# A change to a kernel

A Trainium2 kernel in Tile. Each change is traced through the code before it is run; then its result is given, and at the end why.

## The inputs

From the reference program:

~~~python
D_MODEL = 2048
BATCH = 1
SEQ = 256
DEPTH = 1
HEAD_DIM = 128
NSA_HEADS = 8
NSA_KV_HEADS = 2
CMP_LEN = 32
CMP_STRIDE = 16
CMP_HIDDEN = 2 * HEAD_DIM
SEL_BLOCK = 64
SEL_TOP_N = 16
NSA_WINDOW = 512
NSA_Q_CHUNK = 64
SWA_HEADS = 8
SWA_KV_HEADS = 2
SWA_WINDOW = 128
MOBA_HEADS = 8
MOBA_KV_HEADS = 2
MOBA_BLOCK = 256
MOBA_TOP_K = 3
MOBA_Q_CHUNK = 16
BAND_BLOCK = 128
N_BUCKETS = 32
BUCKET_MAX_DIST = 128
TOTAL_HEADS = NSA_HEADS + SWA_HEADS + MOBA_HEADS
N_BRANCHES = 3
MIX_WIDTH = NSA_HEADS * HEAD_DIM
D_FF = 4 * D_MODEL
RMS_EPS = 1e-6
NEG_INF = -1e30
FORCE_SCORE = 1e30
TINY = 1e-30
SPLIT_POINTS = tuple(int(v) for v in np.cumsum(SPLIT_SIZES)[:-1])
D_IN = sum(SPLIT_SIZES)
kernel_name = 'hybrid_nsa_swa_moba_block'
_drawn_inputs = setup_inputs
def setup_inputs(seed: int = 0) -> dict:
    key = jax.random.key(seed)
    ks = jax.random.split(key, 14)
    def nrm(k, shape, scale):
        return jax.random.normal(k, shape, jnp.float32) * scale
    out_scale = (2 * DEPTH) ** -0.5
    return {
        'x': nrm(ks[0], (BATCH, SEQ, D_MODEL), 1.0),
        'w_in': nrm(ks[1], (DEPTH, D_MODEL, D_IN), D_MODEL ** -0.5),
        'cmp_pos': nrm(ks[2], (DEPTH, 2, CMP_LEN, HEAD_DIM), 0.1),
        'cmp_w1': nrm(ks[3], (DEPTH, 2, CMP_LEN * HEAD_DIM, CMP_HIDDEN), (CMP_LEN * HEAD_DIM) ** -0.5),
        'cmp_w2': nrm(ks[4], (DEPTH, 2, CMP_HIDDEN, HEAD_DIM), CMP_HIDDEN ** -0.5),
        'swa_sinks': nrm(ks[5], (DEPTH, SWA_HEADS), 1.0),
        'w_branch': nrm(ks[6], (DEPTH, N_BRANCHES, MIX_WIDTH, D_MODEL), MIX_WIDTH ** -0.5),
        'w_out': nrm(ks[7], (DEPTH, D_MODEL, D_MODEL), D_MODEL ** -0.5 * out_scale),
        'w_mlp_in': nrm(ks[8], (DEPTH, D_MODEL, D_FF), D_MODEL ** -0.5),
        'w_mlp_out': nrm(ks[9], (DEPTH, D_FF, D_MODEL), D_FF ** -0.5 * out_scale),
        'norm_mix': 1.0 + nrm(ks[10], (DEPTH, D_MODEL), 0.02),
        'norm_mlp': 1.0 + nrm(ks[11], (DEPTH, D_MODEL), 0.02),
        'norm_final': 1.0 + nrm(ks[12], (D_MODEL,), 0.02),
        'rel_bias': nrm(ks[13], (N_BUCKETS, TOTAL_HEADS), 0.5),
    }
def setup_inputs(seed=0):
    import zlib
    import numpy as np
    out = dict(_drawn_inputs(seed))
    spreads = {}
    factors = {'cmp_pos': 5.363,
     'swa_sinks': 45.06,
     'norm_mix': 8.0,
     'norm_mlp': 10.901,
     'norm_final': 8.474}
    for name, (base, spread) in spreads.items():
        noise = np.random.default_rng([zlib.crc32(name.encode()), seed]).standard_normal(out[name].shape)
        drawn = base * np.exp(spread * noise) if base else spread * noise
        out[name] = jnp.asarray(drawn.astype(out[name].dtype))
    for name, factor in factors.items():
        out[name] = (out[name] * factor).astype(out[name].dtype)
    return out
~~~

## The kernel

This version passes the check below.

~~~python
from contextlib import ExitStack
import concourse.bass as bass
import concourse.tile as tile
from concourse import mybir
from concourse._compat import with_exitstack
from concourse.masks import make_identity
F32 = mybir.dt.float32
F32R = mybir.dt.float32r
AF = mybir.ActivationFunctionType
OP = mybir.AluOpType
AX = mybir.AxisListType
S = 256
D = 2048
KT = D // 128
FF = 8192
NEG = -1e30
TINY = 1e-30
EPS = 1e-6
SCALE = 128.0 ** -0.5
NB = 383
AHEAD = 3
RAWS = 4
AQ, AKC, AVC, AKS, AVS, AKW, AVW = 0, 1024, 1280, 1536, 1792, 2048, 2304
BQ, BK, BV = 2584, 3608, 3864
CQ, CK, CV = 4120, 5144, 5400
GATE = 5656
@with_exitstack
def hybrid_block(ctx: ExitStack, tc: tile.TileContext, x, w_in, cmp_pos, cmp_w1, cmp_w2, swa_sinks,
                 w_branch, w_out, w_mlp_in, w_mlp_out, norm_mix, norm_mlp, norm_final, rel_bias,
                 onehot, rmask, cmask, out):
    nc = tc.nc
    big = ctx.enter_context(tc.tile_pool(name="big", bufs=6))
    ring = ctx.enter_context(tc.tile_pool(name="ring", bufs=4))
    cst = ctx.enter_context(tc.tile_pool(name="cst", bufs=1))
    att = ctx.enter_context(tc.tile_pool(name="att", bufs=1))
    psum = ctx.enter_context(tc.tile_pool(name="psum", bufs=2, space=bass.MemoryType.PSUM))
    dram = ctx.enter_context(tc.tile_pool(name="dram", bufs=1, space=bass.MemoryType.DRAM))
    ctx.enter_context(tc.manual_schedule())
    def bigt(shape, dt, name):
        return big.tile(shape, dt, name=name, tag="big")
    def bank(name="bank"):
        return psum.tile([128, 512], F32, name=name, tag="at")
    def obank(name="obank"):
        return psum.tile([128, 512], F32, name=name, tag="o")
    def pair(name="pair"):
        return psum.tile([128, 2, 512], F32, name=name, tag="mm")
    steps = []
    tasks = []
    def add(src, a, b, mm, pre=None, post=None):
        steps.append((src, a, b, mm, pre, post))
    loaded = {}
    def load(j):
        src, a, b = steps[j][:3]
        loaded[j] = ring.tile([128, a, b], F32, name="raw", tag="raw", bufs=RAWS)
        nc.sync.dma_start(loaded[j], src)
    def fetch(j):
        if j not in loaded:
            load(j)
        raw = loaded.pop(j)
        a, b = steps[j][1:3]
        hi = ring.tile([128, a, b], F32R, name="hi", tag="hi")
        lo = ring.tile([128, a, b], F32R, name="lo", tag="lo")
        nc.scalar.activation(hi, raw, AF.Copy)
        nc.vector.tensor_tensor(lo, raw, hi.bitcast(F32), op=OP.subtract)
        return hi, lo
    def advance():
        while tasks:
            try:
                next(tasks[0][1])
                return
            except StopIteration:
                tasks.pop(0)
    def drain(name):
        while any(t[0] == name for t in tasks):
            advance()
    xt = bigt([128, 2, D], F32, "xt")
    def load_x(c0, c1):
        nc.sync.dma_start(xt[:, :, c0:c1], x[0, :, c0:c1].rearrange("(t p) d -> p t d", p=128))
    ident = cst.tile([128, 128], F32, name="ident")
    make_identity(nc, ident)
    mix_rows = att.tile([16, 128], F32, name="mix_rows", tag="Lc")
    nc.scalar.dma_start(mix_rows, norm_mix[0].rearrange("(a b) -> a b", b=128))
    rows = att.tile([80, 128], F32, name="rows", tag="P1l")
    nc.gpsimd.dma_start(rows[0:16, :], norm_mlp[0].rearrange("(a b) -> a b", b=128))
    nc.gpsimd.dma_start(rows[16:80, :], cmp_pos[0].rearrange("a l d -> (a l) d"))
    warm = cst.tile([128, 1], F32, name="warm")
    nc.vector.memset(warm, 0.0)
    nc.scalar.activation(warm, warm, AF.Exp)
    rb = cst.tile([32, 24], F32, name="rb")
    nc.gpsimd.dma_start(rb, rel_bias)
    oh = att.tile([32, NB], F32, name="oh", tag="P0")
    nc.gpsimd.dma_start(oh, onehot)
    rm = att.tile([24, NB], F32, name="rm", tag="hu")
    nc.gpsimd.dma_start(rm, rmask)
    cm = cst.tile([128, 2, 16], F32, name="cm")
    nc.gpsimd.dma_start(cm, cmask)
    sink = cst.tile([128, 8], F32, name="sink")
    nc.gpsimd.dma_start(sink, swa_sinks.to_broadcast([128, 8]))
    w2 = att.tile([128, 2, 2, 128], F32, name="w2", tag="P1")
    nc.gpsimd.dma_start(w2, cmp_w2[0].rearrange("s (a p) d -> p s a d", p=128))
    nhalf = cst.tile([128, 2], F32, name="nhalf")
    nc.vector.memset(nhalf, -0.5)
    ones = att.tile([128, 128], F32, name="ones", tag="Lc")
    nc.vector.memset(ones, 1.0)
    hm = cst.tile([128, 4], F32, name="hm")
    nc.vector.tensor_reduce(hm, ident.rearrange("p (h c) -> p h c", h=4), axis=AX.X, op=OP.add)
    part = cst.tile([128, 2, 4], F32, name="part")
    rs = cst.tile([128, 2], F32, name="rs")
    rsh = cst.tile([128, 2], F32, name="rsh")
    rbc = cst.tile([128, 256], F32, name="rbc")
    gains = cst.tile([128, 96], F32, name="gains")
    HT = [bigt([128, 8, 512], F32R, f"HT{i}") for i in range(2)]
    def split_scaled(tiles, k, src, g0):
        d = [tiles[(k + a) // 8][:, (k + a) % 8] for a in range(2)]
        g = [gains[:, g0 + k + a:g0 + k + a + 1] for a in range(2)]
        for a in range(2):
            nc.scalar.activation(d[a][:, 0:256], src[:, a], AF.Copy, scale=g[a])
        for a in range(2):
            nc.vector.scalar_tensor_tensor(d[a][:, 256:512], src[:, a], g[a], d[a][:, 0:256].bitcast(F32),
                                           op0=OP.mult, op1=OP.subtract)
    def gain_columns(src, c0, n):
        pc = obank("pc")
        nc.tensor.transpose(pc[:, 0:n], src, ident[0:n, 0:n])
        nc.vector.tensor_copy(gains[:, c0:c0 + n], pc[:, 0:n])
    def x_block(i):
        b = bank("xT").rearrange("p (a q) -> p a q", a=2)
        for a in range(2):
            k = 2 * i + a
            for tt in range(2):
                nc.tensor.transpose(b[:, a, tt * 128:(tt + 1) * 128], xt[:, tt, k * 128:(k + 1) * 128], ident)
        split_scaled(HT, 2 * i, b, 0)
    def first_norm():
        for _ in range(8):
            yield
        for c in range(4):
            for tt in range(2):
                squares(xt, tt, c)
            yield
        nc.vector.tensor_reduce(rs, part, axis=AX.X, op=OP.add)
        nc.vector.tensor_scalar(rs, rs, 1.0 / D, EPS, op0=OP.mult, op1=OP.add)
        nc.gpsimd.tensor_tensor(rs, rs, nhalf, op=OP.pow)
        nc.vector.tensor_scalar(rsh, rs, 0.5, None, op0=OP.mult)
        diag = att.tile([128, 2, 128], F32, name="diag", tag="L0")
        for tt in range(2):
            nc.vector.tensor_scalar(diag[:, tt], ident, rs[:, tt:tt + 1], None, op0=OP.mult)
        yield
        pr = obank("pr")
        nc.tensor.matmul(pr[:, 0:256], ones, diag.rearrange("p t q -> p (t q)"), start=True, stop=True)
        nc.vector.tensor_copy(rbc, pr[:, 0:256])
        yield
        gain_columns(rows, 16, 80)
    def bias_rows():
        pr = obank("pr")
        nc.tensor.matmul(pr[0:24, 0:NB], rb, oh, start=True, stop=True)
        nc.vector.tensor_tensor(rm, pr[0:24, 0:NB], rm, op=OP.add)
        yield
        nc.gpsimd.dma_start(scr[:, :, 0:NB], rm[:, None, :].to_broadcast([24, RB, NB]))
        load_master(0, 0)
        yield
    RB = 16
    scr = dram.tile([24, RB, 384], F32, name="scr")
    masters = {}
    def load_master(m, g):
        t = att.tile([128, 4, 256], F32, name="master")
        for a in range(128 // RB):
            nc.gpsimd.dma_start(
                t[a * RB:(a + 1) * RB],
                bass.AP(tensor=scr.tensor, offset=scr.offset + (m * 8 + g * 4) * RB * 384 + 127 - a * RB,
                        ap=[[383, RB], [RB * 384, 4], [1, 256]]))
        masters[m, g] = t
    def dmajor(w, c0, rhs, evac, kts=KT, pre=None, cuts=(0, 4, 8, 12, 16)):
        st = {}
        for k0, k1 in zip(cuts, cuts[1:]):
            src = w[k0 * 128:k1 * 128, c0:c0 + 256].rearrange("(k p) c -> p k c", p=128)
            def mm(hi, lo, k0=k0, k1=k1):
                if k0 == 0:
                    st["ps"] = pair()
                ps = st["ps"]
                for k in range(k1 - k0):
                    kt = k0 + k
                    r = rhs(kt)
                    for c in range(2):
                        cs = slice(c * 128, (c + 1) * 128)
                        if kt:
                            nc.tensor.matmul(ps[:, c, 0:256], lo[:, k, cs], r[:, 0:256],
                                             start=False, stop=False)
                        nc.tensor.matmul(ps[:, c, :], hi[:, k, cs], r, start=kt == 0, stop=kt == kts - 1)
                        if not kt:
                            nc.tensor.matmul(ps[:, c, 0:256], lo[:, k, cs], r[:, 0:256],
                                             start=False, stop=False)
            add(src, k1 - k0, 256, mm, pre if k0 == 0 else None,
                (lambda: evac(st["ps"])) if k1 == kts else None)
    def tmajor(w, c0, n, lhs, evac, kts=KT, kc=2, pre=None):
        st = {}
        for k0 in range(0, kts, kc):
            src = w[k0 * 128:(k0 + kc) * 128, c0:c0 + n].rearrange("(k p) c -> p k c", p=128)
            def mm(hi, lo, k0=k0):
                if k0 == 0:
                    st["ps"] = pair()
                ps = st["ps"]
                for k in range(kc):
                    kt = k0 + k
                    l = lhs(kt)
                    for tt in range(2):
                        o = ps[:, tt, 0:n]
                        lh = l[:, tt * 128:(tt + 1) * 128]
                        ll = l[:, 256 + tt * 128:256 + (tt + 1) * 128]
                        nc.tensor.matmul(o, lh, hi[:, k], start=kt == 0, stop=False)
                        nc.tensor.matmul(o, lh, lo[:, k], start=False, stop=False)
                        nc.tensor.matmul(o, ll, hi[:, k], start=False, stop=kt == kts - 1)
            add(src, kc, n, mm, pre if k0 == 0 else None,
                (lambda: evac(st["ps"])) if k0 + kc == kts else None)
    def hT(kt):
        return HT[kt // 8][:, kt % 8]
    def by_column(dst):
        nc.vector.tensor_tensor(dst, dst, rbc[:, None, :].to_broadcast([128, 2, 256]), op=OP.mult)
    def evac_d(dst, scaled=True):
        def f(ps):
            if scaled:
                drain("N")
            t = att.tile([128, 2, 256], F32, name="half")
            nc.scalar.activation(t, ps[:, :, 256:512], AF.Copy)
            nc.vector.tensor_tensor(dst, ps[:, :, 0:256], t, op=OP.add)
            if scaled:
                by_column(dst)
        return f
    def by_row(dst, ps, c0, n, func, scale):
        for tt in range(2):
            nc.scalar.activation(dst[:, tt], ps[:, tt, c0:c0 + n], func, scale=scale[:, tt:tt + 1])
    w = w_in[0]
    qT, kT, vt = {}, {}, {}
    def proj_q(m, c0, g):
        def pre():
            if g == 0:
                qT[m] = att.tile([128, 8, 256], F32, name="qT", bufs=2)
        def ev(ps):
            evac_d(qT[m][:, 2 * g:2 * g + 2])(ps)
        dmajor(w, c0 + g * 256, hT, ev, pre=pre)
    def proj_k(key, c0, scaled=True, **kw):
        def ev(ps):
            kT[key] = att.tile([128, 2, 256], F32, name="kv", tag="kv", bufs=4)
            evac_d(kT[key], scaled)(ps)
        dmajor(w, c0, hT, ev, **kw)
    def store_v(key, ps):
        v = vt[key] = att.tile([128, 2, 2, 256], F32R, name="vt", bufs=3)
        for tt in range(2):
            nc.scalar.activation(v[:, 0, tt], ps[:, tt, 0:256], AF.Copy, scale=rs[:, tt:tt + 1])
        for tt in range(2):
            nc.vector.scalar_tensor_tensor(v[:, 1, tt], ps[:, tt, 0:256], rs[:, tt:tt + 1],
                                           v[:, 0, tt].bitcast(F32), op0=OP.mult, op1=OP.subtract)
    def proj_v(key, c0):
        def ev(ps):
            store_v(key, ps)
        tmajor(w, c0, 256, hT, ev, kc=4)
    agate = cst.tile([128, 2, 24], F32, name="agate")
    def proj_vw():
        def ev(ps):
            store_v("w", ps)
            by_row(agate, ps, 256, 24, AF.Tanh, rsh)
            nc.vector.tensor_scalar(agate, agate, 1.0, 0.5, op0=OP.add, op1=OP.mult)
            tasks.append(("A", attn_a(0)))
            tasks.append(("A", attn_a(1)))
        tmajor(w, AVW, 280, hT, ev, kc=2)
    XF = {}
    craw = {}
    cps = {}
    kcT = cst.tile([128, 2, 32], F32, name="kcT")
    nc.vector.memset(kcT, 0.0)
    vcr = cst.tile([128, 2, 128], F32, name="vcr")
    fold = cst.tile([128, 32], F32, name="fold")
    nc.vector.tensor_reduce(fold, ident.rearrange("p (j c) -> p c j", j=4), axis=AX.X, op=OP.add)
    def build_blocks(s, key):
        if s == 0:
            XF["t"] = att.tile([128, 2, 32, 32], F32, name="xf", tag="qT", bufs=2)
            nc.vector.memset(XF["t"][:, :, :, 30:32], 0.0)
        xf = XF["t"][:, s]
        k = kT[key]
        by_column(k)
        for a in range(2):
            p = gains[:, 32 + s * 32 + a * 16:32 + s * 32 + (a + 1) * 16]
            for v in range(2):
                nc.vector.tensor_tensor(
                    xf[:, a * 16:(a + 1) * 16, v * 15:(v + 1) * 15],
                    k[:, v, a * 16:a * 16 + 240].rearrange("p (c b) -> p b c", b=16),
                    p[:, :, None].to_broadcast([128, 16, 15]), op=OP.add)
            yield
        yield
    def load_cmp(n):
        i, q = divmod(n, 4)
        if q == 0:
            craw[i] = bigt([128, 16, 256], F32, "craw")
        r0 = ((i % 2) * 16 + q * 4) * 128
        nc.sync.dma_start(craw[i][:, q * 4:(q + 1) * 4],
                          cmp_w1[0, i // 2, r0:r0 + 512, :].rearrange("(k p) c -> p k c", p=128))
    def compress(i):
        s, h = divmod(i, 2)
        if h == 0:
            drain("X%d" % s)
            cps[s] = obank("cps")
        ps = cps[s]
        for q in range(4):
            for j in range(4):
                nc.tensor.matmul(ps[j * 32:(j + 1) * 32, 0:256], XF["t"][:, s, h * 16 + q * 4 + j],
                                 craw[i][:, q * 4 + j], start=h == 0 and q == 0, stop=h == 1 and q == 3,
                                 skip_group_check=True)
        if h == 1:
            tasks.append(("C%d" % s, finish(s, ps)))
    def finish(s, ps):
        yield
        cs = att.tile([128, 256], F32, name="cs", tag="Lc")
        nc.vector.tensor_copy(cs, ps[:, 0:256])
        yield
        yield
        pt = bank("cT")
        u = pt[:, 0:60].rearrange("p (a c) -> p a c", a=2)
        for a in range(2):
            nc.tensor.matmul(u[:, a], cs[:, a * 128:(a + 1) * 128], fold[:, 0:30], start=True, stop=True)
        yield
        uu = att.tile([128, 2, 30], F32, name="uu")
        v = att.tile([128, 2, 30], F32, name="uv")
        nc.vector.tensor_copy(uu, u)
        nc.vector.tensor_tensor(v, uu, uu, op=OP.mult)
        nc.vector.tensor_tensor(v, v, uu, op=OP.mult)
        nc.vector.scalar_tensor_tensor(v, v, 0.044715, uu, op0=OP.mult, op1=OP.add)
        yield
        nc.scalar.activation(v, v, AF.Tanh, scale=0.7978845608028654)
        nc.vector.scalar_tensor_tensor(v, v, 1.0, uu, op0=OP.add, op1=OP.mult)
        if s == 0:
            nc.vector.tensor_scalar(uu, v, 0.5, None, op0=OP.mult)
            yield
            pk = bank("kc")
            for a in range(2):
                nc.tensor.matmul(pk[:, 0:30], w2[:, 0, a], uu[:, a], start=a == 0, stop=a == 1)
            yield
            nc.vector.tensor_copy(kcT[:, :, 0:15], pk[:, 0:30].rearrange("p (g c) -> p g c", g=2))
        else:
            gr = att.tile([128, 2, 2, 4, 32], F32, name="gr", tag="L1")
            nc.vector.memset(gr, 0.0)
            for a in range(2):
                for g in range(2):
                    nc.vector.tensor_scalar(gr[:, a, g, :, 0:15],
                                            v[:, a, None, g * 15:(g + 1) * 15].to_broadcast([128, 4, 15]),
                                            0.5, None, op0=OP.mult)
            yield
            pk = bank("vc")
            for g in range(2):
                for a in range(2):
                    nc.tensor.matmul(pk[:, g * 128:(g + 1) * 128], gr[:, a, g].rearrange("p h c -> p (h c)"),
                                     w2[:, 1, a], start=a == 0, stop=a == 1)
            yield
            nc.vector.tensor_copy(vcr, pk[:, 0:256].rearrange("p (g d) -> p g d", g=2))
        yield
    oT = {}
    def new_o(m):
        if m not in oT:
            oT[m] = bigt([128, 8, 512], F32R, "oT")
    def core(m, g, q, k, v, o, first, last, gate):
        M = masters[m, g]
        h0 = 4 * g
        qp = att.tile([128, 2, 4, 128], F32R, name="qp", tag="P0")
        kp = att.tile([128, 2, 256], F32R, name="kp", tag="P1")
        for p, src in ((kp, k[:, g]), (qp, q[:, h0:h0 + 4, 128:256])):
            nc.scalar.activation(p[:, 0], src, AF.Copy)
            nc.vector.tensor_tensor(p[:, 1], src, p[:, 0].bitcast(F32), op=OP.subtract)
        yield
        passes = ((0, 0), (0, 1), (1, 0))
        L1 = att.tile([128, 4, 256], F32, name="L1", tag="L1")
        L0 = att.tile([128, 4, 128], F32, name="L0", tag="L0")
        sb = []
        for i in range(2):
            b = bank("s1").rearrange("p (h k) -> p h k", h=2)
            for h in range(2):
                for n, (a, c) in enumerate(passes):
                    nc.tensor.matmul(b[:, h], qp[:, a, 2 * i + h], kp[:, c], start=n == 0, stop=n == 2)
            sb.append(b)
        yield
        for i in range(2):
            nc.vector.scalar_tensor_tensor(L1[:, 2 * i:2 * i + 2], sb[i], SCALE,
                                           M[:, 2 * i:2 * i + 2], op0=OP.mult, op1=OP.add)
        b = bank("s0").rearrange("p (h k) -> p h k", h=4)
        for h in range(4):
            nc.tensor.matmul(b[:, h], q[:, h0 + h, 0:128], k[:, g, 0:128], start=True, stop=True)
        yield
        nc.vector.scalar_tensor_tensor(L0, b, SCALE, M[:, :, 128:256], op0=OP.mult, op1=OP.add)
        if g == 0 and last:
            load_master(m, 1)
        nm = att.tile([128, 2, 4], F32, name="nm", bufs=2)
        nc.vector.tensor_reduce(nm[:, 1], L1, axis=AX.X, op=OP.max, negate=True)
        nc.vector.tensor_reduce(nm[:, 0], L0, axis=AX.X, op=OP.max, negate=True)
        sk = None
        if m == 1:
            sk = sink[:, None, h0:h0 + 4].to_broadcast([128, 2, 4])
            nc.vector.scalar_tensor_tensor(nm, sk, -1.0, nm, op0=OP.mult, op1=OP.min)
        yield
        sm = att.tile([128, 2, 4], F32, name="sm", bufs=2)
        for h in range(4):
            nc.scalar.activation(L1[:, h], L1[:, h], AF.Exp, bias=nm[:, 1, h:h + 1], accum_out=sm[:, 1, h:h + 1])
        yield
        for h in range(4):
            nc.scalar.activation(L0[:, h], L0[:, h], AF.Exp, bias=nm[:, 0, h:h + 1], accum_out=sm[:, 0, h:h + 1])
        if m == 1:
            es = att.tile([128, 2, 4], F32, name="es")
            nc.vector.tensor_tensor(es, nm, sk, op=OP.add)
            nc.scalar.activation(es, es, AF.Exp)
            nc.vector.tensor_tensor(sm, sm, es, op=OP.add)
        nc.vector.tensor_scalar(sm, sm, TINY, None, op0=OP.max)
        nc.vector.reciprocal(sm, sm)
        if gate is not None:
            nc.vector.tensor_tensor(sm, sm, gate, op=OP.mult)
        yield
        for h in range(4):
            nc.vector.tensor_scalar(L1[:, h], L1[:, h], sm[:, 1, h:h + 1], None, op0=OP.mult)
        for h in range(4):
            nc.vector.tensor_scalar(L0[:, h], L0[:, h], sm[:, 0, h:h + 1], None, op0=OP.mult)
        yield
        tb = []
        for i in range(2):
            b = bank("pt").rearrange("p (h k) -> p h k", h=4)
            for h in range(4):
                nc.tensor.transpose(b[:, h], L1[:, h, i * 128:(i + 1) * 128], ident)
            tb.append(b)
        yield
        P0 = [att.tile([128, 4, 256], F32R, name="P0", tag=t) for t in ("P0", "L1")]
        P1 = [att.tile([128, 4, 128], F32R, name="P1", tag=t) for t in ("P1", "P1l")]
        def parts_of(p, cs, src):
            nc.scalar.activation(p[0][:, :, cs], src, AF.Copy)
            nc.vector.tensor_tensor(p[1][:, :, cs], src, p[0][:, :, cs].bitcast(F32), op=OP.subtract)
        parts_of(P0, slice(128, 256), tb[0])
        parts_of(P1, slice(0, 128), tb[1])
        yield
        b = bank("pt").rearrange("p (h k) -> p h k", h=4)
        for h in range(4):
            nc.tensor.transpose(b[:, h], L0[:, h], ident)
        yield
        parts_of(P0, slice(0, 128), b)
        yield
        for i in range(2):
            ob = o[i].rearrange("p (h t) -> p h t", h=2)
            hs = slice(2 * i, 2 * i + 2)
            for n, (a, c) in enumerate(passes):
                nc.tensor.matmul(ob, v[:, a, 0, g * 128:(g + 1) * 128], P0[c][:, hs],
                                 start=first and n == 0, stop=False, skip_group_check=True)
            for n, (a, c) in enumerate(passes):
                nc.tensor.matmul(ob[:, :, 128:256], v[:, a, 1, g * 128:(g + 1) * 128], P1[c][:, hs],
                                 start=False, stop=last and n == 2, skip_group_check=True)
        yield
    def store_o(m, g, o):
        new_o(m)
        for i in range(2):
            ob = o[i].rearrange("p (h t) -> p h t", h=2)
            dst = oT[m][:, 4 * g + 2 * i:4 * g + 2 * i + 2]
            nc.scalar.activation(dst[:, :, 0:256], ob, AF.Copy)
            nc.vector.tensor_tensor(dst[:, :, 256:512], ob, dst[:, :, 0:256].bitcast(F32), op=OP.subtract)
    def attn(m, g, q, k, v):
        o = [obank(), obank()]
        yield from core(m, g, q, k, v, o, True, True, None)
        store_o(m, g, o)
        yield
    def attn_a(g):
        q, M, h0 = qT[0], masters[0, g], 4 * g
        gate = agate.rearrange("p t (h b) -> p t h b", b=3)
        o = [obank(), obank()]
        bt = bank("sct")[:, 0:256]
        for h in range(4):
            nc.tensor.matmul(bt[h * 32:(h + 1) * 32], kcT[:, g], q[:, h0 + h], start=True, stop=True)
        Lc = att.tile([128, 2, 4, 32], F32, name="Lc", tag="Lc")
        nc.gpsimd.memset(Lc, NEG)
        yield
        LT = att.tile([128, 256], F32, name="LT", tag="P0")
        nc.scalar.activation(LT, bt, AF.Copy)
        yield
        b = bank("sc")[:, 0:256]
        for t in range(2):
            nc.tensor.transpose(b[:, t * 128:(t + 1) * 128], LT[:, t * 128:(t + 1) * 128], ident)
        b = b.rearrange("p (t h c) -> p t h c", t=2, h=4)
        yield
        nc.vector.scalar_tensor_tensor(Lc[:, 1, :, 0:15], b[:, 1, :, 0:15], SCALE,
                                       M[:, :, 31:256:16], op0=OP.mult, op1=OP.add)
        nc.vector.scalar_tensor_tensor(Lc[:, 0, :, 0:7], b[:, 0, :, 0:7], SCALE,
                                       M[:, :, 159:256:16], op0=OP.mult, op1=OP.add)
        nm = att.tile([128, 2, 4], F32, name="nm", bufs=2)
        sm = att.tile([128, 2, 4], F32, name="sm", bufs=2)
        nc.vector.tensor_reduce(nm, Lc, axis=AX.X, op=OP.max)
        yield
        Lv = Lc.rearrange("p t h c -> p (t h) c")
        nc.vector.tensor_tensor(Lv, Lv, nm.rearrange("p t h -> p (t h)")[:, :, None].to_broadcast([128, 8, 32]),
                                op=OP.subtract)
        nc.scalar.activation(Lc, Lc, AF.Exp)
        yield
        for t in range(2):
            nc.vector.tensor_tensor(Lc[:, t, :, 0:16], Lc[:, t, :, 0:16],
                                    cm[:, t, None, :].to_broadcast([128, 4, 16]), op=OP.mult)
        nc.vector.memset(Lv[:, :, 16:32], 0.0)
        nc.vector.tensor_reduce(sm, Lc, axis=AX.X, op=OP.add)
        nc.vector.tensor_scalar(sm, sm, TINY, None, op0=OP.max)
        nc.vector.reciprocal(sm, sm)
        nc.vector.tensor_tensor(sm, sm, gate[:, :, h0:h0 + 4, 0], op=OP.mult)
        nc.vector.tensor_tensor(Lv, Lv, sm.rearrange("p t h -> p (t h)")[:, :, None].to_broadcast([128, 8, 32]),
                                op=OP.mult)
        yield
        b2 = bank("pc")
        for t in range(2):
            nc.tensor.transpose(b2[:, t * 128:(t + 1) * 128], Lc[:, t].rearrange("p h c -> p (h c)"), ident)
        yield
        Pc = att.tile([128, 4, 256], F32, name="Pc", tag="P0")
        for h in range(4):
            nc.scalar.activation(Pc[:, h], b2[:, 0:256], AF.Copy, scale=hm[:, h:h + 1])
        yield
        yield
        for i in range(2):
            nc.tensor.matmul(o[i].rearrange("p (h t) -> p h t", h=2), vcr[:, g], Pc[:, 2 * i:2 * i + 2],
                             start=True, stop=False, skip_group_check=True)
        yield
        yield from core(0, g, q, kT["s"], vt["s"], o, False, False, gate[:, :, h0:h0 + 4, 1])
        yield from core(0, g, q, kT["w"], vt["w"], o, False, True, gate[:, :, h0:h0 + 4, 2])
        store_o(0, g, o)
        yield
    gt = {}
    def gates(m):
        for c in range(4):
            def pre(c=c):
                if c == 0:
                    gt[m] = bigt([128, 2, D], F32, "gt")
            def ev(ps, c=c):
                by_row(gt[m][:, :, c * 512:(c + 1) * 512], ps, 0, 512, AF.Tanh, rsh)
            tmajor(w, GATE + m * D + c * 512, 512, hT, ev, pre=pre)
    mH = []
    def branch(m):
        for c in range(4):
            cs = slice(c * 512, (c + 1) * 512)
            def pre():
                drain("ABC"[m])
            def ev(ps, c=c, cs=cs):
                g = gt[m][:, :, cs]
                nc.vector.scalar_tensor_tensor(g, g, 1.0, ps, op0=OP.add, op1=OP.mult)
                if m:
                    a = gt[0][:, :, cs]
                    nc.vector.tensor_tensor(a, a, g, op=OP.add)
                if m == 2:
                    tasks.append(("M", to_dmajor(gt[0], c, mH, None)))
            tmajor(w_branch[0, m], c * 512, 512, lambda kt: oT[m][:, kt], ev, kts=8, pre=pre)
    def to_dmajor(src, c, dst, gain0):
        if not dst:
            dst += [bigt([128, 8, 512], F32R, "dmaj") for _ in range(2)]
        for i in range(2):
            b = bank("tm").rearrange("p (a t) -> p a t", a=2)
            for a in range(2):
                k = c * 4 + i * 2 + a
                for tt in range(2):
                    nc.tensor.transpose(b[:, a, tt * 128:(tt + 1) * 128],
                                        src[:, tt, k * 128:(k + 1) * 128], ident)
            k = c * 4 + i * 2
            if gain0 is None:
                d = dst[k // 8][:, k % 8:k % 8 + 2]
                nc.scalar.activation(d[:, :, 0:256], b, AF.Copy)
                nc.vector.tensor_tensor(d[:, :, 256:512], b, d[:, :, 0:256].bitcast(F32), op=OP.subtract)
            else:
                split_scaled(dst, k, b, gain0)
            yield
    acc = {}
    H2 = []
    def out_proj():
        def reload_x():
            acc["x"] = bigt([128, 2, D], F32, "acc")
            for tt in range(2):
                nc.sync.dma_start(acc["x"][:, tt], x[0, tt * 128:(tt + 1) * 128, :])
        for c in range(4):
            cs = slice(c * 512, (c + 1) * 512)
            def pre(c=c):
                if c == 0:
                    reload_x()
            def ev(ps, c=c, cs=cs):
                a = acc["x"][:, :, cs]
                nc.vector.scalar_tensor_tensor(a, ps, 0.5, a, op0=OP.mult, op1=OP.add)
                for tt in range(2):
                    squares(acc["x"], tt, c)
                tasks.append(("H", to_dmajor(acc["x"], c, H2, 16)))
                if c == 3:
                    tasks.append(("R", second_norm()))
            tmajor(w_out[0], c * 512, 512, lambda kt: mH[kt // 8][:, kt % 8], ev, pre=pre)
    def squares(src, tt, c, n=1):
        j = att.tile([128, n * 512], F32, name="junk", tag="L1" if n == 2 else "half")
        nc.scalar.activation(j, src[:, tt, c * 512:(c + n) * 512], AF.Square,
                             accum_out=part[:, tt, c:c + 1])
        if n == 2:
            nc.vector.memset(part[:, tt, c + 1:c + 2], 0.0)
    r2 = cst.tile([128, 2], F32, name="r2")
    def second_norm():
        nc.vector.tensor_reduce(r2, part, axis=AX.X, op=OP.add)
        nc.vector.tensor_scalar(r2, r2, 1.0 / D, EPS, op0=OP.mult, op1=OP.add)
        nc.vector.reciprocal(r2, r2)
        yield
    hid = {}
    parts = [(4 * i, 4) for i in range(7)] + [(28, 3), (31, 1)]
    def mlp_in(p):
        for g in range(parts[p][1]):
            def ev(ps, g=g):
                if g == 0:
                    hid[p] = bigt([128, 8, 512], F32R, "hid")
                t = att.tile([128, 2, 256], F32, name="half")
                u = att.tile([128, 2, 256], F32, name="hu", tag="hu")
                d = hid[p][:, 2 * g:2 * g + 2]
                nc.scalar.activation(t, ps[:, :, 256:512], AF.Copy)
                nc.vector.tensor_tensor(u, ps[:, :, 0:256], t, op=OP.add)
                nc.vector.scalar_tensor_tensor(u, u, 0.0, u, op0=OP.max, op1=OP.mult)
                nc.scalar.activation(d[:, :, 0:256], u, AF.Copy)
                nc.vector.tensor_tensor(d[:, :, 256:512], u, d[:, :, 0:256].bitcast(F32), op=OP.subtract)
            dmajor(w_mlp_in[0], (parts[p][0] + g) * 256, lambda kt: H2[kt // 8][:, kt % 8], ev)
    def mlp_out(p):
        for c in range(4):
            cs = slice(c * 512, (c + 1) * 512)
            def ev(ps, c=c, cs=cs):
                for tt in range(2):
                    a = acc["x"][:, tt, cs]
                    nc.vector.scalar_tensor_tensor(a, ps[:, tt], r2[:, tt:tt + 1], a, op0=OP.mult, op1=OP.add)
            tmajor(w_mlp_out[0, parts[p][0] * 256:sum(parts[p]) * 256], c * 512, 512,
                   lambda kt: hid[p][:, kt], ev, kts=2 * parts[p][1])
    fin = {}
    def mlp_last(p):
        keep = []
        r0 = parts[p][0] * 256
        def products(o, tt, c):
            hi, lo = keep[c]
            for k in range(2):
                lh = hid[p][:, k, tt * 128:(tt + 1) * 128]
                ll = hid[p][:, k, 256 + tt * 128:256 + (tt + 1) * 128]
                nc.tensor.matmul(o, lh, hi[:, k], start=k == 0, stop=False)
                nc.tensor.matmul(o, lh, lo[:, k], start=False, stop=False)
                nc.tensor.matmul(o, ll, hi[:, k], start=False, stop=k == 1)
        def add_to(o, tt, c0, c1):
            a = acc["x"][:, tt, c0 * 512:c1 * 512]
            nc.vector.scalar_tensor_tensor(a, o, r2[:, tt:tt + 1], a, op0=OP.mult, op1=OP.add)
            squares(acc["x"], tt, c0, c1 - c0)
        def second_token_tile():
            bs = [bank(), bank(), obank(), obank()]
            for c in range(4):
                products(bs[c], 1, c)
            for c in range(4):
                add_to(bs[c], 1, c, c + 1)
                if c:
                    times_gain(c - 1)
                if c == 0:
                    last_norm(0)
            times_gain(3)
            last_norm(1)
        def times_gain(c):
            cs = slice(c * 512, (c + 1) * 512)
            nc.vector.tensor_tensor(fin["o"][:, 1, cs], acc["x"][:, 1, cs], fin["g"][:, cs], op=OP.mult)
        st = {}
        for c in range(4):
            def mm(hi, lo, c=c):
                keep.append((hi, lo))
                if c % 2 == 0:
                    st["ps"] = pair()
                products(st["ps"][:, c % 2], 0, c)
                if c % 2:
                    add_to(st["ps"].rearrange("p a b -> p (a b)"), 0, c - 1, c + 1)
                    cs = slice((c - 1) * 512, (c + 1) * 512)
                    nc.gpsimd.tensor_tensor(fin["o"][:, 0, cs], acc["x"][:, 0, cs], fin["g"][:, cs], op=OP.mult)
                if c == 3:
                    second_token_tile()
            add(w_mlp_out[0, r0:r0 + 256, c * 512:(c + 1) * 512].rearrange("(k p) c -> p k c", p=128), 2, 512, mm)
    def load_nf():
        fin["g"] = bigt([128, D], F32, "nf")
        fin["o"] = bigt([128, 2, D], F32, "fin")
        nc.gpsimd.dma_start(fin["g"], norm_final.rearrange("(o d) -> o d", o=1).to_broadcast([128, D]))
    def last_norm(tt):
        s = rs[:, tt:tt + 1]
        o, a, g = fin["o"][:, tt], acc["x"][:, tt], fin["g"]
        nc.vector.tensor_reduce(s, part[:, tt], axis=AX.X, op=OP.add)
        nc.vector.tensor_scalar(s, s, 1.0 / D, EPS, op0=OP.mult, op1=OP.add)
        nc.gpsimd.tensor_tensor(s, s, nhalf[:, tt:tt + 1], op=OP.pow)
        rows = out[0, tt * 128:(tt + 1) * 128]
        if tt == 0:
            nc.scalar.activation(o[:, 0:1024], o[:, 0:1024], AF.Copy, scale=s)
            nc.sync.dma_start(rows[:, 0:1024], o[:, 0:1024])
            nc.gpsimd.tensor_tensor(o[:, 1024:2048], o[:, 1024:2048], s.to_broadcast([128, 1024]), op=OP.mult)
            nc.sync.dma_start(rows[:, 1024:2048], o[:, 1024:2048])
        else:
            nc.vector.tensor_scalar(o[:, 0:640], o[:, 0:640], s, None, op0=OP.mult)
            nc.sync.dma_start(rows[:, 0:640], o[:, 0:640])
            nc.scalar.activation(o[:, 1280:2048], o[:, 1280:2048], AF.Copy, scale=s)
            nc.vector.tensor_scalar(o[:, 640:1280], o[:, 640:1280], s, None, op0=OP.mult)
            nc.scalar.dma_start(rows[:, 1280:2048], o[:, 1280:2048])
            nc.sync.dma_start(rows[:, 640:1280], o[:, 640:1280])
    def job(f, *a, **kw):
        n = len(steps)
        f(*a, **kw)
        r = steps[n:]
        del steps[n:]
        return r
    def after(step, f):
        g = step[5]
        return step[:5] + ((lambda: (g() if g else None, f())),)
    def before(step, f):
        g = step[4]
        return step[:4] + ((lambda: (f(), g() if g else None)),) + step[5:]
    def mix(a, b):
        n = max(len(a), len(b))
        r = []
        for i in range(n):
            r += a[i:i + 1] + b[i:i + 1]
        return r
    cuts = (0, 2, 4, 8, 12, 16)
    c0, c1 = job(proj_k, "c", AKC, False, cuts=cuts), job(proj_k, "cv", AVC, False, cuts=cuts)
    c0[-1] = after(c0[-1], lambda: tasks.append(("X0", build_blocks(0, "c"))))
    c1[-1] = after(c1[-1], lambda: tasks.append(("X1", build_blocks(1, "cv"))))
    steps += mix(c0, c1)
    for i, j in enumerate((1, 2, 4, 5, 6, 7)):
        steps[j] = before(steps[j], lambda i=i: x_block(i + 2))
    proj_k("s", AKS)
    for g in range(4):
        proj_q(0, AQ, g)
    proj_v("s", AVS)
    proj_k("w", AKW)
    n = len(steps)
    proj_vw()
    for i in range(16):
        j = 9 + 2 * i
        steps[j] = before(steps[j], lambda i=i: load_cmp(i))
        if i % 4 == 3:
            steps[j + 3] = before(steps[j + 3], lambda i=i: compress(i // 4))
    steps[n - 4] = before(steps[n - 4], lambda: tasks.append(("P", bias_rows())))
    proj_k("b", BK)
    proj_v("b", BV)
    for g in range(4):
        proj_q(1, BQ, g)
    gates(0)
    g1 = job(gates, 1)
    steps += g1[:16]
    def start_attn(m, key):
        drain("ABC"[m - 1])
        load_master(m, 0)
        for g in range(2):
            tasks.append(("ABC"[m], attn(m, g, qT[m], kT[key], vt[key])))
    br = job(branch, 0)
    steps += [before(br[0], lambda: start_attn(1, "b"))] + br[1:]
    proj_k("c2", CK)
    proj_v("c2", CV)
    for g in range(4):
        proj_q(2, CQ, g)
    steps += g1[16:]
    br = job(branch, 1)
    steps += [before(br[0], lambda: start_attn(2, "c2"))] + br[1:]
    gates(2)
    branch(2)
    n = len(steps)
    out_proj()
    steps[n + 6] = before(steps[n + 6], lambda: drain("M"))
    n = len(steps)
    mlp_in(0)
    steps[n + 3] = before(steps[n + 3], lambda: drain("H"))
    for p in range(1, len(parts)):
        mlp_in(p)
        mlp_out(p - 1)
    n = len(steps)
    mlp_last(len(parts) - 1)
    steps[n - 4] = before(steps[n - 4], load_nf)
    ready = {}
    load_x(0, 256)
    load(0)
    load_x(256, 512)
    load(1)
    load_x(512, 1024)
    load(2)
    load(3)
    load_x(1024, 1536)
    load_x(1536, 2048)
    gain_columns(mix_rows, 0, 16)
    x_block(0)
    ready[0] = fetch(0)
    ready[1] = fetch(1)
    x_block(1)
    ready[2] = fetch(2)
    tasks.append(("N", first_norm()))
    late = None
    for j in range(len(steps)):
        _, _, _, mm, pre, post = steps[j]
        if pre:
            pre()
        advance()
        if late:
            late()
        for i in range(j + AHEAD, min(j + RAWS - 1, len(steps))):
            if i not in loaded and i not in ready:
                load(i)
        if j + AHEAD < len(steps):
            ready[j + AHEAD] = fetch(j + AHEAD)
        mm(*ready.pop(j))
        late = post
_INS = ['x', 'w_in', 'cmp_pos', 'cmp_w1', 'cmp_w2', 'swa_sinks', 'w_branch', 'w_out', 'w_mlp_in', 'w_mlp_out',
        'norm_mix', 'norm_mlp', 'norm_final', 'rel_bias']
def _constants():
    import math
    import numpy as np
    dist = 255 - np.arange(NB)
    n = np.maximum(dist, 0)
    ratio = np.log(np.maximum(n, 1).astype(np.float32) / 16) / math.log(128 / 16)
    bucket = np.where(n < 16, n, np.minimum(16 + (ratio * 16).astype(np.int32), 31))
    onehot = ((bucket[None, :] == np.arange(32)[:, None]) & (dist >= 0)[None, :]).astype(np.float32)
    rmask = np.where(dist < 0, NEG, 0.0)[None, :].repeat(24, 0)
    rmask[8:16, dist >= 128] = NEG
    t = np.arange(128)[:, None, None] + 128 * np.arange(2)[None, :, None]
    c = np.arange(16)[None, None, :]
    cmask = ((t >= 16 * c + 31) & (c < 15)).astype(np.float32)
    return {"onehot": onehot, "rmask": rmask.astype(np.float32), "cmask": cmask}
def kernel(**inputs):
    import numpy as np
    import concourse.bacc as bacc
    from concourse.bass_utils import run_bass_kernel_spmd
    nc = bacc.Bacc("TRN2", target_bir_lowering=False, num_devices=1)
    arrays, args = {}, []
    named = [(n, np.ascontiguousarray(inputs[n])) for n in _INS] + list(_constants().items())
    for name, a in named:
        arrays[f"in_{name}_dram"] = a
        args.append(nc.dram_tensor(f"in_{name}_dram", a.shape, mybir.dt.from_np(a.dtype), kind="ExternalInput").ap())
    args.append(nc.dram_tensor("out_0_dram", (1, S, D), F32, kind="ExternalOutput").ap())
    with tile.TileContext(nc) as tc:
        hybrid_block(tc, *args)
    r = run_bass_kernel_spmd(nc, [arrays], core_ids=[0])
    return r.results[0]["out_0_dram"]
~~~

## The check

Each version is built for the chip and then run in the instruction-level simulator with its race detector on. The run must end, and the outputs must be finite and agree with the reference within bounds. A version can fail by a data race, a semaphore race, a deadlock, NaN or inf, wrong values, a read of memory that it has not written, or a refusal by the build. The simulator fills memory that was never written with NaN and refuses most reads of bytes that still belong to an earlier tile. Tile gives a tile its slot at its first write; tiles of one tag take their slots in the order in which the code first writes them, while other ready work may be reordered; a deadlock over slots is found when the kernel is built.

## Change 1, to the kernel above

~~~diff
--- before.py
+++ after.py
@@ -591,21 +591,38 @@
         nc.vector.reciprocal(r2, r2)
         yield
     hid = {}
-    parts = [(4 * i, 4) for i in range(7)] + [(28, 3), (31, 1)]
+    parts = [(8 * i, 8) for i in range(7)] + [(56, 6)]
+    def transposed(p, u, per_step):
+        t = att.tile([128, 8, 256], F32, name="t", tag="qT", bufs=2)
+        n = 0
+        for tt in range(2):
+            for i in range(4):
+                rows = u[32 * i:32 * i + 32, tt].rearrange("p (k j c) -> p k j c", j=4, c=32)
+                for j in range(4):
+                    at = tt * 128 + 32 * i
+                    nc.vector.transpose(t[32 * j:32 * j + 32, :, at:at + 32], rows[:, :, j])
+                    n += 1
+                    if n % per_step == 0:
+                        yield
+        yield
+        for k in (0, 4):
+            v = t[:, k:k + 4]
+            nc.vector.tensor_tensor(v, v, v, op=OP.mult)
+            nc.scalar.activation(hid[p][:, k:k + 4, 0:256], v, AF.Copy)
+            nc.vector.tensor_tensor(hid[p][:, k:k + 4, 256:512], v, hid[p][:, k:k + 4, 0:256].bitcast(F32),
+                                    op=OP.subtract)
+            yield
     def mlp_in(p):
-        for g in range(parts[p][1]):
-            def ev(ps, g=g):
-                if g == 0:
+        st = {}
+        for c in range(2):
+            def ev(ps, c=c):
+                if c == 0:
                     hid[p] = bigt([128, 8, 512], F32R, "hid")
-                t = att.tile([128, 2, 256], F32, name="half")
-                u = att.tile([128, 2, 256], F32, name="hu", tag="hu")
-                d = hid[p][:, 2 * g:2 * g + 2]
-                nc.scalar.activation(t, ps[:, :, 256:512], AF.Copy)
-                nc.vector.tensor_tensor(u, ps[:, :, 0:256], t, op=OP.add)
-                nc.vector.scalar_tensor_tensor(u, u, 0.0, u, op0=OP.max, op1=OP.mult)
-                nc.scalar.activation(d[:, :, 0:256], u, AF.Copy)
-                nc.vector.tensor_tensor(d[:, :, 256:512], u, d[:, :, 0:256].bitcast(F32), op=OP.subtract)
-            dmajor(w_mlp_in[0], (parts[p][0] + g) * 256, lambda kt: H2[kt // 8][:, kt % 8], ev)
+                    st["u"] = att.tile([128, 2, 1024], F32, name="u", tag="qT", bufs=2)
+                nc.scalar.activation(st["u"][:, :, c * 512:(c + 1) * 512], ps, AF.Relu)
+                if c:
+                    tasks.append(("T%d" % p, transposed(p, st["u"], 3 if p in (0, 7) else 2)))
+            tmajor(w_mlp_in[0], p * 1024 + c * 512, 512, lambda kt: H2[kt // 8][:, kt % 8], ev)
     def mlp_out(p):
         for c in range(4):
             cs = slice(c * 512, (c + 1) * 512)
@@ -613,17 +630,19 @@
                 for tt in range(2):
                     a = acc["x"][:, tt, cs]
                     nc.vector.scalar_tensor_tensor(a, ps[:, tt], r2[:, tt:tt + 1], a, op0=OP.mult, op1=OP.add)
-            tmajor(w_mlp_out[0, parts[p][0] * 256:sum(parts[p]) * 256], c * 512, 512,
-                   lambda kt: hid[p][:, kt], ev, kts=2 * parts[p][1])
+            def pre():
+                drain("T%d" % p)
+            tmajor(w_mlp_out[0, parts[p][0] * 128:sum(parts[p]) * 128], c * 512, 512,
+                   lambda kt: hid[p][:, kt], ev, kts=parts[p][1], pre=pre)
     fin = {}
-    def mlp_last(p):
+    def mlp_last(p, k0):
         keep = []
-        r0 = parts[p][0] * 256
+        r0 = (8 * p + k0) * 128
         def products(o, tt, c):
             hi, lo = keep[c]
             for k in range(2):
-                lh = hid[p][:, k, tt * 128:(tt + 1) * 128]
-                ll = hid[p][:, k, 256 + tt * 128:256 + (tt + 1) * 128]
+                lh = hid[p][:, k0 + k, tt * 128:(tt + 1) * 128]
+                ll = hid[p][:, k0 + k, 256 + tt * 128:256 + (tt + 1) * 128]
                 nc.tensor.matmul(o, lh, hi[:, k], start=k == 0, stop=False)
                 nc.tensor.matmul(o, lh, lo[:, k], start=False, stop=False)
                 nc.tensor.matmul(o, ll, hi[:, k], start=False, stop=k == 1)
@@ -749,12 +768,13 @@
     steps[n + 6] = before(steps[n + 6], lambda: drain("M"))
     n = len(steps)
     mlp_in(0)
-    steps[n + 3] = before(steps[n + 3], lambda: drain("H"))
+    steps[n + 6] = before(steps[n + 6], lambda: drain("H"))
     for p in range(1, len(parts)):
         mlp_in(p)
         mlp_out(p - 1)
+    mlp_out(7)
     n = len(steps)
-    mlp_last(len(parts) - 1)
+    mlp_last(7, 6)
     steps[n - 4] = before(steps[n - 4], load_nf)
     ready = {}
     load_x(0, 256)
~~~

### Trace

1. The diff, hunk by hunk.
 - `parts` becomes eight entries: `(0,8)` to `(48,8)`, then `(56,6)`, counted in 128-row tiles.
 - `transposed` is new. It holds a `t` tile (tag `qT`, `bufs=2`), 32 DVE block transposes, then a square and a hi/lo split into `hid[p]`.
 - `mlp_in` becomes token-major: two column groups of 512, and a `u` tile, also tag `qT`. Tags `half` and `hu` drop out of this path.
 - `mlp_out` gains `pre` with `drain("T%d" % p)` and 128-row offsets.
 - `mlp_last` gains `k0`.
 - The driver moves the `H` drain to `n + 6` and adds `mlp_out(7)` and `mlp_last(7, 6)`.

2. Do the weight ranges still cover 8192? `mlp_in(p)` reads columns `p * 1024 + c * 512`, so p=7, c=1 ends at 8192. `mlp_out(0)` reads rows 0 to 1024. `mlp_out(7)` reads 56·128=7168 to 62·128=7936 with `kts=6`, which is three steps of `kc=2`. `mlp_last(7, 6)` starts at `(8 * p + k0) * 128` = 7936, and two tiles end at 8192. It uses `hid[7][:, 6:8]`. Every row is used once.

3. Is the arithmetic the same? The old code formed max(u,0)·u, and the new code forms Relu and then `v*v`. The old path added the two PSUM halves to complete the lo terms. `tmajor` accumulates its three products in one range, so one read of `ps` is complete. The block from tokens 32i, features (k, j, c) goes to partitions 32j+c, column tt·128+32i, index k. That is the layout `hid[p][:, k]` needs. The Trainium skill's Vector-engine page describes the DVE transpose as independent 32×32 blocks from SBUF to SBUF, and all eight k blocks here are 32 wide. Each transpose has one SBUF input, so the hang rule for two inputs in different quadrants does not apply. `v*v` starts both inputs at partition 0.

4. Is each `H2` block written before it is read? Step n+s of `mlp_in(0)` reads kt 2s and 2s+1. The `H` task for c=3 writes k 12 to 15, first read at step n+6, where `drain("H")` now stands. The c=2 task was appended eight iterations before the c=3 task, so k 8 to 11 are written in time. The `pre` closes this. Task `R` then runs at about n+3 and ends soon after, so the queue is empty before n+16.

5. Space in tag `qT`: `qT` and `xf` are 8 KiB per partition, `u` is 2·1024·4 = 8 KiB, and `t` is 8·256·4 = 8 KiB. There is no growth, but there are exactly two slots. Which tiles hold them in the MLP? `qT[2]` is dead after `attn(2)`, so `u0` and `t0` take both.

6. First trips, with n the first step of `mlp_in(0)`. Each iteration does `pre`, `advance()`, `late()`, `fetch(j + AHEAD)`, then `mm`. Column group 0 is n to n+7, and its `ev` runs in iteration n+8, where `u0` is first written. Group 1 is n+8 to n+15. Its `ev` runs in n+16, after that iteration's `advance()`, and appends `T0`. `T0` first moves in n+17. With `per_step` 3, each advance issues three transposes.

7. When is `u1` first written? `mlp_in(1)` follows directly, because `mlp_out(0)` comes after it. Its group 0 is n+16 to n+23, so its `ev` runs as `late()` in n+24. `T0` has then advanced in n+17 to n+24, eight times, giving 24 transposes. All 16 of tt=0 and those of tt=1, i=0 and 1 are issued. The eight of tt=1, i=2 and 3 still have to read `u0`; they come in n+25 to n+27. Nothing drains `T0` earlier, since `drain("T0")` stands in `mlp_out(0)` at n+32.

8. So can `u1` get a slot at n+24? Both slots are held: `u0` has eight reads left, and `t0` is still being written and then read by the squares. The write `nc.scalar.activation(st["u"][:, :, c * 512:(c + 1) * 512], ps, AF.Relu)` must wait for VectorE transposes that the code issues later. Such a wait alone need not be fatal: `memset(ones)` takes slot `Lc` before the code's later read of `mix_rows`, and there the PE transpose needs nothing behind that memset.

9. Does a cycle close here? After `late()` in n+24 comes `fetch(n+27)`: `nc.scalar.activation(hi, raw, AF.Copy)` sits behind the `u1` write on ScalarE, and `nc.vector.tensor_tensor(lo, raw, hi.bitcast(F32), ...)` waits for `hi` on VectorE. Transposes 25 to 32 follow that `lo` on VectorE. The PSUM page states that the ScalarE and VectorE queues are strict FIFO. In code order, `u1` waits for the transposes, the transposes wait behind `lo`, `lo` waits for `hi`, and `hi` waits behind `u1`. That is a circle.

10. Could reordering break it? A scheduler free to lift `hi` over the blocked `u1` write would let `lo` and the transposes run, and the slot would free. The kernel enters `tc.manual_schedule()`, and its whole loop interleaves by hand. Its definition is not printed, so whether any lifting remains is not shown. The name and the use favour code order per engine.

11. A middle trip: `T1` is appended in n+32 after `drain("T0")`, so `t1` finds `t0` released. `u2` is written 24 advances later; at two per step, 32 transposes need 16. The slot is free. The same spacing holds up to p=7, where no `u8` exists and `T7` has the 16 steps of `mlp_out(6)`. Only p=0 lacks an `mlp_out` between, so only `u1` is early.

12. Tag `big` at the end: `load_nf` runs in the last four steps of `mlp_out(7)`, with `acc`, `hid[7]`, `nf` and `fin` live, and `H2` last read in `mlp_in(7)`. Six slots suffice.

13. Weighing: indices, arithmetic and space close. The one open fault is `u1` asking for a third slot of a two-slot tag while `u0` has eight reads to come, with a ScalarE/VectorE circle in code order. If code order is kept, it is certain and met at build. The forecast is a deadlock over the slots of tag `qT`, with some doubt because the scheduler's freedom is unseen.

Verdict before the run: it deadlocks (chance of passing: 30 in 100).

### Result

The version deadlocked.

~~~text
DeadlockException: Deadlock detected!
Tile u_7376 (needed by I-7377, InstActivation from kernel.py::622) is waiting for a slot of tag 'qT' of pool 'att' (bufs=2); all of that tag's slots are held by t_7224, u_7057.
Tile raw_7462 (needed by I-7463, InstDMACopy from kernel.py::55) is waiting for a slot of tag 'raw' (without tag= or offset=, a tile's tag is its name) of pool 'ring' (bufs=4); all of that tag's slots are held by raw_7378, raw_7400, raw_7421, raw_7441.
If the tiles on a line above must be live at the same time, raise bufs= for their tag or give some of them another tag.
  line 838, in kernel: with tile.TileContext(nc) as tc:
~~~

## Trying a fix

Step 7 found this, and step 9 its circle: `u_7376` is `u1` at the Relu write, and `t_7224` and `u_7057` are `t0` and `u0`. All 32 transposes must be issued by the eighth advance, so p=0 needs four per advance instead of three.

~~~diff
--- before.py
+++ after.py
@@ -622,5 +622,5 @@
                 nc.scalar.activation(st["u"][:, :, c * 512:(c + 1) * 512], ps, AF.Relu)
                 if c:
-                    tasks.append(("T%d" % p, transposed(p, st["u"], 3 if p in (0, 7) else 2)))
+                    tasks.append(("T%d" % p, transposed(p, st["u"], 4 if p == 0 else 3 if p == 7 else 2)))
             tmajor(w_mlp_in[0], p * 1024 + c * 512, 512, lambda kt: H2[kt // 8][:, kt % 8], ev)
     def mlp_out(p):
~~~

Advances n+17 to n+24 now issue 8·4 = 32 transposes, and `advance()` precedes `late()` in n+24. The write of `u1` then waits only for reads issued earlier, and takes the slot of `u0`. `t0` is finished by n+27, before `t1` at n+33. Space and arithmetic stay unchanged. The remaining risk is a fault that the deadlock hid, such as the blockwise layout of the three-dimensional transposes. Chance of passing: 88 in 100.

The patched version passed the check.

The run confirms that four transposes per advance for p=0 cure the fault, and the hidden layout risk did not appear; the patched version was not run on a chip. The margin is exact: 8·4 = 32. The patch gives up the thinner spread of `T0`. "must be issued by the eighth advance" is too strict: what counts is that no transpose of `u0` stands on VectorE behind the `lo` of `fetch(n+27)`, whose `hi` follows the Relu write on ScalarE. As `advance()` precedes `late()` and the fetch, the eighth advance is the last ordinary chance for that. No other trip needs mending.

## Why change 1 failed

A first write that takes a used slot waits for every reader of the tile that held it. A reader issued before it is safe. One issued later is safe too, as with `memset(ones)` in step 8, unless it sits behind the write itself or behind work that waits on the write. Here the last eight transposes do sit so, behind `lo` and `hi`, and the deadlock shows that they were not lifted ahead. The four `raw` tiles that still hold their slots in the message fit this: the fetches after the Relu write did not finish. Before the change, `mlp_in` wrote `half` and `hu` and read them within the same `ev`, so no task carried reads past the next write.

On a chip. The build stops while the instructions are being ordered, so no program exists and nothing reaches a chip.

The trace in hindsight. The forecast was right, by the right cause. Steps 7 to 9 decided it.

Step 11 is false in "`T7` has the 16 steps of `mlp_out(6)`": `T7` is appended after the first step's `advance()`, so 15 advances remain. That is still enough for the 11 that its transposes need, and for the two more that the squares take.

Step 10 guessed that code order per engine is kept, since the definition of `manual_schedule()` is not printed; the result settles that nothing was lifted far enough to free the slot. The patched version moves only the transposes of p=0 ahead of the write, and it passes.

To carry over. When a tile is moved into a tag shared with a spread-out task, count how many of that task's reads are issued before the next first write under the tag, above all on the first trip, where the stage that drains the task may not yet stand between. Then check whether the remaining reads sit behind that write itself or behind work that waits on that write.
